# A change to a kernel

A Trainium2 kernel in raw Bass. Each change is traced through the code before it is run; then its result is given, and at the end why.

## The inputs

From the reference program:

~~~python
D_MODEL = 1024
BATCH = 1
SEQ = 1024
DEPTH = 1
CHUNK = 64
D_POOL = D_MODEL // 2
POOL_WINDOWS = (2, 4, 8, 16)
POOL_GROUPS = len(POOL_WINDOWS)
POOL_GC = D_POOL // POOL_GROUPS
D_MLSTM = D_MODEL // 2
N_HEADS = 4
HEAD_DIM = D_MLSTM // N_HEADS
CONV_K = 4
N_GROUPS = 4
EXPERTS_PER_GROUP = 8
N_EXPERTS = N_GROUPS * EXPERTS_PER_GROUP
TOP_K = 2
D_EXPERT = D_MODEL // 2
MOE_BLOCK = 128
EPS = 1e-6
SPLIT_SIZES = (D_POOL, D_MLSTM, D_MLSTM, D_MLSTM, D_MLSTM, N_HEADS, N_HEADS, D_MODEL, D_MODEL)
N_IN = sum(SPLIT_SIZES)
DEPTH_2 = 2
D_INNER = 2 * D_MODEL
N_BRANCH = 4
BRANCH_W = D_INNER // N_BRANCH
HGRN_HEADS = 4
RET_HEADS = 4
RET_DECAY_EXP0 = 5.0
ROPE_BASE = 10000.0
SSM_HEAD_DIM = 64
SSM_HEADS = BRANCH_W // SSM_HEAD_DIM
SSM_GROUPS = 2
SSM_STATE = 128
SSM_CONV = 4
SSM_CONV_CH = BRANCH_W + 2 * SSM_GROUPS * SSM_STATE
SSM_DT_MIN = 0.001
SSM_DT_MAX = 0.1
GLA_HEADS = 4
GLA_KEY_W = BRANCH_W // 2
GLA_LOWRANK = 16
GLA_GATE_TEMP = 16.0
def setup_inputs(seed=0):
    out = dict(first_inputs(seed))
    for name, value in second_inputs(seed + 1).items():
        if name != "x":
            out[name + "_2"] = value
    return out
def setup_inputs(seed=0):
    import zlib
    import numpy as np
    out = dict(_drawn_inputs(seed))
    spreads = {}
    factors = {'b_rg': 8.0, 'ssm_a_log_2': 3.661, 'ssm_d_2': 8.0, 'ssm_norm_g_2': 2.908}
    for name, (base, spread) in spreads.items():
        noise = np.random.default_rng([zlib.crc32(name.encode()), seed]).standard_normal(out[name].shape)
        drawn = base * np.exp(spread * noise) if base else spread * noise
        out[name] = jnp.asarray(drawn.astype(out[name].dtype))
    for name, factor in factors.items():
        out[name] = (out[name] * factor).astype(out[name].dtype)
    return out
~~~

## The kernel

This version passes the check below. Parts that the changes do not touch are left out, as marked.

~~~python
from contextlib import ExitStack
import numpy as np
import concourse.bass as bass
from concourse import mybir
F32 = mybir.dt.float32
F32R = mybir.dt.float32r
I32 = mybir.dt.int32
U32 = mybir.dt.uint32
ALU = mybir.AluOpType
ACT = mybir.ActivationFunctionType
AX = mybir.AxisListType.X
EPS = 1e-6
NT = 20
NB = 48
BIG = 1.0e4
# ... lines 16 to 22 stand in the diff
      "dskip": 90, "bgk": 94, "lb0": 96, "lb1": 100, "fin": 104}
P2N = 112
SHARED = {
    "gate_rows": "rows fabs flog fcum ig_rel wi_log em_log kw_log sp_log m_scan fmix lb_dif vec",
# ... lines 27 to 32 left out
    "routing": "route router diag_g row_scale logits gates dest block_e n_blocks tab_ix tab_gate hot",
# ... lines 34 to 48 left out
    "rest": "h_lo y_lo wo_lo h_scaled mg_lo",
    "expert_sums": "xT_turn gu_half gu_mm hT2_turn yo_half yo_mm",
    "expert_acts": "xT_hi we_hi gate_silu yb",
# ... lines 52 to 55 left out
class Marks:
    def __init__(self):
        self.sem, self.n, self.place, self.dry = {}, {}, {}, True
    def up(self, signal, *key, by=1):
        name = HOME.get(signal, signal)
        n = self.n[name] = self.n.get(name, 0) + by
        assert not self.dry or (signal,) + key not in self.place
        self.place[(signal,) + key] = n
        return self.sem.get(name), by
    def at(self, signal, *key):
        if self.dry:
            return None, 1
        return self.sem[HOME.get(signal, signal)], self.place[(signal,) + key]
class Room:
    def __init__(self, pieces):
        self.free = [(p, ()) for p in pieces]
        self.has, self.was, self.low = {}, {}, 0
    def take(self, *key):
        self.take_piece(self.free[0][0], *key)
    def take_piece(self, piece, *key):
        ends = dict(self.free)[piece]
# ... lines 77 to 80 left out
    def give(self, key, *ends):
        self.free.append((self.has[key], ends))
# ... lines 83 to 115 left out
def build(nc, d, out):
    ctx = ExitStack()
    with ctx:
        def sb(name, shape, dt=F32):
            return ctx.enter_context(nc.sbuf_tensor(name, shape, dt))
# ... lines 121 to 134 left out
        CT = sb("CT", [128, C_END])
        RM = sb("RM", [128, 1024])
        LM = sb("LM", [128, 7 * 64], I32)
        PV = sb("PV", [128, P1N + 2 * P2N])
        SM = sb("SM", [128, 256])
        MD = sb("MD", [128, 80])
        LB = sb("LB", [128, 12])
        GK = sb("GK", [16, 512])
# ... lines 143 to 149 stand in the diff
        yd = nc.dram_tensor("y_scratch", (2, 2048, 1024), F32, kind="Internal").ap()
        marks = Marks()
        up, at = marks.up, marks.at
        wa = Room(range(NT))
# ... lines 154 to 157 left out
        def tl(*key):
            i = wa.has[key]
            return WA[:, i * 1024:(i + 1) * 1024]
# ... lines 161 to 163 left out
        def ps(*key):
            return bank_aps[banks.has[key]]
        def free(e, room, *key):
            for end in room.was[key]:
                e.wait_ge(*at(*end))
# ... lines 169 to 171 left out
        ident = CT[:, C_ID:C_ID + 128]
        ones = CT[:, C_ONE:C_ONE + 128]
        posm = CT[:, C_POSM:C_POSM + 128]
        negm = CT[:, C_NEGM:C_NEGM + 128]
        strict = CT[:, C_STR:C_STR + 128]
        iota = CT[:, C_IOTA:C_IOTA + 128]
        eps = CT[:, C_EPS:C_EPS + 1]
        ident8 = CT[0:8, C_ID:C_ID + 8]
# ... lines 180 to 342 left out
        def tensor_turned_back(t, c):
            t.wait_ge(*at("ya_sum", c))
            for i in range(2):
                free(t, banks, "yT", c, i)
                for q in range(4):
                    o = t.transpose(ps("yT", c, i)[:, q * 128:(q + 1) * 128],
                                    tl("ya", c, 0)[:, (4 * i + q) * 128:(4 * i + q + 1) * 128], ident)
# ... lines 350 to 357 stand in the diff
                xs = X[:, 4 * i:4 * i + 4, c * 128:(c + 1) * 128]
                v.wait_ge(*at("yT_mm", c, i))
                v.tensor_tensor(xs, xs, ps("yT", c, i).rearrange("p (m t) -> p m t", t=128), ALU.add).then_inc(*up("x_moe", c, i))
        FIRST = 32
# ... lines 362 to 364 left out
        def moe_plan():
# ... lines 366 to 376 left out
            brief("table", end=("tab_gate",))
            for nm, key, end in (("hot", ("PL",), ("dest",)), ("places", ("wrt",), ("hT_turn", 7, 1))):
# ... lines 379 to 383 left out
            for k in range(2):
                wa.give(("hot", k), ("tab_mm", k))
                wa.give(("places", k), ("tab_mm", k))
# ... lines 387 to 392 left out
            for j in range(FIRST + 1):
# ... lines 394 to 416 left out
                if 0 < j < FIRST:
# ... lines 418 to 422 left out
            loose.free = [(n, ends) for n, ends in loose.free if n > 4]
            for j in range(FIRST, NB):
# ... lines 425 to 440 left out
            wa.give(("r3",), ("yb", NB - 1, 1))
            for room, base in ((loose, 10), (rounds, 0)):
                for n, ends in room.free:
                    if n >= base:
                        for i in range(2):
                            wa.free.append((pair_tile[room is rounds, n] + i, ends))
            wss.free.append((2, dict(loose.free)[5]))
            stored = ((f"yb_out{NB % 2}", NB - 2), (f"yb_out{(NB - 1) % 2}", NB - 1))
            wa.free = [(i, ends + stored) for i, ends in wa.free]
            for c in range(8):
                for k in range(2):
                    wa.take("ya", c, k)
            wa.take("r", ("l", 0))
            banks.take("rms", ("l", 0), 0)
            for c in range(8):
                wa.give(("ya", c, 1), ("ya_sum", c))
                wa.give(("ya", c, 0), ("yT_mm", c, 1))
# ... lines 458 to 465 left out
        def routing_room():
# ... lines 467 to 470 left out
            for i in sorted((i for i in order if i + 1 in order), key=lambda i: max(order[i], order[i + 1])):
                if len(chosen) < 10 and not {i, i + 1} & chosen:
                    chosen |= {i, i + 1}
                    n = len(chosen) // 2 - 1
                    ends = dict(wa.free)
                    if n < 4:
                        rounds.free.append((n, ends[i] + ends[i + 1]))
# ... lines 478 to 497 left out
        def loose_pieces():
            r, w = dict(raws.free), dict(wss.free)
            for n, ends in enumerate((r[0], r[0] + r[1], r[1], w[0], w[1], w[2])):
                loose.free.append((n, ends))
# ... lines 502 to 513 left out
        def expert_start(j):
            wa.take("xr", j)
            for i in range(2):
                brief("xT", j, i, end=("xT_lo", j, i))
            wa.give(("xr", j), ("xT_turn", j, 1))
# ... lines 519 to 524 left out
        def expert_end(j):
            for i in range(2):
                brief("yo", j, i, end=("yb", j, i))
            wa.give(("hid", j), ("yo_mm", j))
            loose.give(("wd", j, 0), ("yo_half", j))
            loose.give(("wd", j, 1), ("yo_mm", j))
            wa.take("yb", j)
            wa.give(("yb", j), (f"yb_out{j % 2}", j))
        def raw_piece(*key):
            return piece_aps[loose.has[key]]
        def piece_sem(*key):
            return f"expert_weights{loose.has[key]}"
        def rounded(j, p):
            i = pair_tile[True, rounds.has["wg", j, p]]
            return WAR[:, i * 1024:(i + 2) * 1024]
        def rest_of(j, p):
            return rest_aps[loose.has["wg", j, p]]
        def skip_rest(e, was):
            for name, n in was.items():
                if marks.n[name] > n:
                    if n:
                        e.wait_ge(marks.sem.get(name), n)
                    e.sem_inc(marks.sem.get(name), marks.n[name] - n)
        def extra_blocks(e, blocks, block, names, j=FIRST):
            if j < NB:
                was = {name: marks.n.get(name, 0) for name in names}
                with e.If(blocks > j):
                    block(j)
                    extra_blocks(e, blocks, block, names, j + 1)
                with e.Else():
                    skip_rest(e, was)
        RT = {}
        def views():
            if "gl" in RT:
                return RT
            R, r3, EH = tl("R"), tl("r3"), tl("EH")
            tab = r3[:, 256:912]
# ... lines 562 to 567 left out
                w = R[:, o:o + n]
                RT[nm] = w.rearrange("p (c n) -> p c n", n=inner) if inner else w
                o += n
            RT.update(GT=r3[:, 0:16].rearrange("p (k c) -> p k c", k=2), ex=r3[:, 16:24], den=r3[:, 24:32],
# ... lines 572 to 578 stand in the diff
                free(s, loose, *key)
                s.dma_start(raw_piece(*key), src).then_inc(*up(piece_sem(*key), *key, by=16))
            def up_and_gate(j):
                for p in range(4):
# ... lines 583 to 589 left out
            for j in range(FIRST):
                if j + 2 < FIRST:
# ... lines 592 to 594 left out
            V = views()
            s.wait_ge(*at("n_blocks"))
            s.wait_ge(*at("block_e"))
            blocks = s.value_load(V["NBK"][0:1, 0:1], min_val=FIRST, max_val=NB)
            def block(j):
                e = s.value_load(V["BI"][0:1, j - FIRST:j - FIRST + 1], min_val=0, max_val=31)
                def matrix(nm):
                    return d[nm][0] if marks.dry else d[nm][bass.ds(e, 1)].rearrange("o p n -> p (o n)")
                for p in range(4):
                    load_piece(("wg", j, p), matrix(("weg", "weu")[p % 2])[:, p // 2 * 2048:(p // 2 + 1) * 2048])
                for p in range(2):
                    load_piece(("wd", j, p), matrix("wed")[:, p * 2048:(p + 1) * 2048])
            extra_blocks(s, blocks, block, [f"expert_weights{n}" for n in range(11)])
# ... lines 608 to 618 left out
        def vector_router(v):
# ... lines 620 to 622 left out
            v.tensor_tensor(w, w, g.unsqueeze(2).broadcast_to([128, 8, 36]), ALU.mult).then_inc(*up("router"))
            vector_diagonal(v, 0)
        def vector_diagonal(v, n):
# ... lines 626 to 630 left out
            v.tensor_tensor(o.rearrange("p (k n) -> p k n", n=128), ident.unsqueeze(1).broadcast_to([128, 4, 128]),
                            g.unsqueeze(2).broadcast_to([128, 4, 128]), ALU.mult).then_inc(*up("diag_g", n))
# ... lines 633 to 674 left out
        def moe_scalar(a):
            V = views()
            def row(c):
# ... lines 678 to 688 left out
                a.dma_start(h2d[c * 128:(c + 1) * 128, :], tl("stg", c)).then_inc(*up(f"h2_out{c // 2}", c, by=16))
# ... lines 690 to 705 left out
                a.activation(half(tl("hid", j), 0), ps("gate", j), ACT.Silu).then_inc(*up("gate_silu", j))
            def close(j):
                yb = tl("yb", j)
                free(a, wa, "yb", j)
# ... lines 710 to 719 stand in the diff
            start(0)
            a.wait_ge(*at("tab_gate"))
            for j in range(FIRST + 1):
                if j + 1 < FIRST:
                    scalar_expert_split(a, j + 1, 0)
                    scalar_expert_split(a, j + 1, 1)
                if j < FIRST:
                    gate(j)
                if j + 1 < FIRST:
                    start(j + 1)
                    scalar_expert_split(a, j + 1, 2)
                    scalar_expert_split(a, j + 1, 3)
                if j:
# ... lines 733 to 746 stand in the diff
                scalar_chunk_square(a, c)
            scalar_first_root(a, 0)
            for c in (4, 5):
                scalar_chunk_square(a, c)
        def moe_tensor(t):
            V = views()
# ... lines 753 to 765 left out
            for j in range(8):
                n = 8 - j
                o = t.matmul(b[:, (j + 1) * 32:288].rearrange("p (c n) -> p c n", n=32), ones,
                             OH[:, j * 32:(j + 1) * 32].unsqueeze(1).broadcast_to([128, n, 32]), start=False, stop=j == 7)
# ... lines 770 to 772 left out
            free(t, banks, "table")
# ... lines 774 to 776 left out
                    o = t.matmul(ps("table")[:, 0:96], c8(tl("hot", k))[:, c, :], tl("places", k)[:, c * 96:(c + 1) * 96],
                                 start=(k, c) == (0, 0), stop=(k, c) == (1, 7))
                o.then_inc(*up("tab_mm", k))
            def start(j):
                t.wait_ge(*at(gsem(j), "xr", j))
# ... lines 782 to 825 left out
            for j in range(FIRST + 1):
# ... lines 827 to 830 left out
                if j + 1 < FIRST:
# ... lines 832 to 834 left out
            blocks = t.value_load(V["NBK"][0:1, 0:1], min_val=FIRST, max_val=NB)
            def block(j):
                start(j)
                hidden(j)
                turn(j)
                close(j)
            extra_blocks(t, blocks, block, ["expert_sums"])
# ... lines 842 to 850 left out
        def gsem(j):
            return f"gathered{j % 8}" if j < FIRST else f"gathered_block{j}"
        def moe_gpsimd(g):
            V = views()
            g.wait_ge(*at("tab_ix"))
            for n in range(4):
                g.wait_ge(*at(f"h2_out{n}", 2 * n + 1))
            def block(j):
                free(g, wa, "xr", j)
# ... lines 860 to 886 stand in the diff
            w = tl("wrt")
            blk = CT[:, C_BLK:C_BLK + 32]
            free(v, wa, "r3")
            v.tensor_scalar(far, blk, 31.0 * 128.0, None, ALU.subtract).then_inc(*up("route", "far"))
# ... lines 891 to 897 left out
            v.tensor_tensor(V["L"], ps("logit")[:, 0:288].rearrange("p (c n) -> p c n", n=36),
                            V["rcol"].unsqueeze(2).broadcast_to([128, 8, 36]), ALU.mult).then_inc(*up("route", "scaled"))
            v.wait_ge(*at("route", "scaled"))
            v.tensor_tensor(V["L"], V["L"], w[:, 288:324].unsqueeze(1).broadcast_to([128, 8, 36]), ALU.add).then_inc(*up("logits"))
            v.wait_ge(*at("logits"))
            def first_max(vals, n, mx, oh, ix, tag):
                io = iota[:, 0:n].unsqueeze(1).broadcast_to([128, 8, n])
                v.tensor_reduce(mx, vals, AX, ALU.max).then_inc(*up("route", tag, 0))
                v.wait_ge(*at("route", tag, 0))
                v.tensor_tensor(oh, vals, mx.unsqueeze(2).broadcast_to([128, 8, n]), ALU.is_lt).then_inc(*up("route", tag, 1))
                v.wait_ge(*at("route", tag, 1))
                v.scalar_tensor_tensor(out=oh, in0=oh, scalar=1000.0, in1=io, op0=ALU.mult, op1=ALU.add).then_inc(*up("route", tag, 2))
                v.wait_ge(*at("route", tag, 2))
                v.tensor_reduce(ix, oh, AX, ALU.min).then_inc(*up("route", tag, 3))
                v.wait_ge(*at("route", tag, 3))
                v.tensor_tensor(oh, io, ix.unsqueeze(2).broadcast_to([128, 8, n]), ALU.is_equal).then_inc(*up("route", tag, 4))
# ... lines 914 to 916 left out
            v.tensor_tensor(xx, el, goh.unsqueeze(3).broadcast_to([128, 8, 4, 8]), ALU.mult).then_inc(*up("route", "xx"))
            v.wait_ge(*at("route", "xx"))
            v.tensor_reduce(es, xx.rearrange("p c g n -> p c n g"), AX, ALU.add).then_inc(*up("route", "es"))
# ... lines 920 to 922 left out
            v.scalar_tensor_tensor(out=e2, in0=oh1, scalar=-3.0e38, in1=es, op0=ALU.mult, op1=ALU.add).then_inc(*up("route", "e2"))
            v.wait_ge(*at("route", "e2"))
            first_max(e2, 8, m2, oh2, V["i2"], "e2")
            v.tensor_tensor(o12, oh1, oh2, ALU.add).then_inc(*up("route", "o12"))
            EH = V["EH"]
# ... lines 928 to 933 left out
            v.tensor_tensor(V["ge"], gl, V["gm"].unsqueeze(2).broadcast_to([128, 8, 4]), ALU.subtract).then_inc(*up("route", "ge"))
            GT, ex, den = V["GT"], V["ex"], V["den"]
            v.tensor_tensor(ex, m2, m1, ALU.subtract).then_inc(*up("route", "ex"))
# ... lines 937 to 943 left out
            v.tensor_scalar(den, ex, 1.0, None, ALU.add).then_inc(*up("route", "den"))
# ... lines 945 to 955 left out
            v.tensor_scalar(ci, b[:, 256:288], 127.0, None, ALU.add).then_inc(*up("route", "ci"))
            v.wait_ge(*at("route", "ci"))
            v.tensor_scalar(ci, ci, 7, None, ALU.arith_shift_right).then_inc(*up("route", "cs"))
            v.wait_ge(*at("route", "cs"))
            v.tensor_scalar(pad, ci, -1.0, 0.0, ALU.add, ALU.max).then_inc(*up("route", "pad"))
            v.wait_ge(*at("route", "pad"))
            v.tensor_tensor_scan(pend, ones[:, 0:32], pad, 0.0, ALU.mult, ALU.add).then_inc(*up("route", "pend"))
            v.wait_ge(*at("route", "pend"))
            v.tensor_tensor(poff, pend, pad, ALU.subtract).then_inc(*up("route", "poff"))
# ... lines 965 to 975 left out
            v.tensor_tensor(rk.rearrange("p (c n) -> p c n", n=32), b[:, 0:256].rearrange("p (c n) -> p c n", n=32),
                            blk.unsqueeze(1).broadcast_to([128, 8, 32]), ALU.add).then_inc(*up("route", "rk"))
            v.wait_ge(*at("route", "rk"))
            v.tensor_tensor(rk, rk, jump, ALU.add).then_inc(*up("route", "place"))
            v.wait_ge(*at("route", "place"))
            DS, DI = V["DS"], V["DI"]
            x = PL[:, 256:768]
            v.tensor_tensor(x.rearrange("p (k n) -> p k n", k=2), rk.unsqueeze(1).broadcast_to([128, 2, 256]),
                            EH[:, 0:512].rearrange("p (k n) -> p k n", k=2), ALU.mult).then_inc(*up("route", "pl"))
            v.wait_ge(*at("route", "pl"))
            v.tensor_reduce(DS, x.rearrange("p (c n) -> p c n", n=32), AX, ALU.add).then_inc(*up("route", "ds"))
            v.wait_ge(*at("route", "ds"))
            v.tensor_scalar(DI, DS, 1.0, None, ALU.mult).then_inc(*up("dest"))
            v.wait_ge(*at("dest"))
            v.tensor_scalar(V["sh"], DI, 7, None, ALU.arith_shift_right).then_inc(*up("route", "sh"))
# ... lines 991 to 997 left out
            for k in range(2):
                hot, places = c8(tl("hot", k)), tl("places", k)[:, 0:768].rearrange("p (c n) -> p c n", n=96)
                jj = EH[:, k * 384:(k + 1) * 384].rearrange("p (c n) -> p c n", n=48)
                pb, jb = (V[nm][:, 8 * k:8 * k + 8].unsqueeze(2) for nm in ("pb", "jb"))
                v.tensor_tensor(jj, iota[:, 0:48].unsqueeze(1).broadcast_to([128, 8, 48]), jb.broadcast_to([128, 8, 48]),
                                ALU.is_equal).then_inc(*up("route", "jj", k))
                free(v, wa, "hot", k)
# ... lines 1005 to 1016 stand in the diff
            w_ = BE[:, 0:512].rearrange("p (j e) -> p j e", e=32)
            v.tensor_tensor(w_, pend.unsqueeze(1).broadcast_to([128, 16, 32]), iota[:, 0:16].unsqueeze(2).broadcast_to([128, 16, 32]),
                            ALU.is_le).then_inc(*up("route", "le"))
            v.wait_ge(*at("route", "le"))
            v.tensor_reduce(BE[:, 512:528], w_, AX, ALU.add).then_inc(*up("route", "be"))
# ... lines 1022 to 1032 left out
                v.tensor_tensor(hid, hid, ps("up", j), ALU.mult).then_inc(*up("hid", j))
# ... lines 1034 to 1040 left out
            for j in range(FIRST + 1):
                if j + 1 < FIRST:
# ... lines 1043 to 1053 left out
            blocks = v.value_load(V["NBK"][0:1, 0:1], min_val=FIRST, max_val=NB)
            def block(j):
                start(j)
                for p in range(4):
                    vector_expert_split(v, j, p)
                gate(j)
                turn(j)
# ... lines 1061 to 1072 left out
        KIND = "ssgghhhhrrrr"
        PLACE = (0, 1, 0, 1, 0, 1, 2, 3, 0, 1, 2, 3)
# ... lines 1075 to 1131 left out
        def k_ready(U):
            kind = KIND[U % 12]
# ... lines 1134 to 1171 left out
        def sync_raw(s, layer, m):
            src = SRC[layer][m][0]
            free(s, raws, "raw", layer, m)
            s.dma_start(raw(layer, m)[:, 0:src.shape[1]], src).then_inc(*up(raw_sem(layer, m), layer, m, by=16))
# ... lines 1176 to 1284 left out
        def sync_emit(s, U, n, ready):
            i = BRANCH[U % 12] + n
            if i not in (6, 7):
                s.wait_ge(*at(*ready))
                s.dma_start(yd[U // 12, i * 128:(i + 1) * 128, :], tl("y", U, n)).then_inc(*up(f"y{i}", U // 12, "store", by=16))
# ... lines 1290 to 1311 left out
        def tensor_states(t, U):
            t.wait_ge(*at("copied", "v", owner(U), 3))
            for i in range(2):
                free(t, banks, "kv", U, i)
                t.wait_ge(*at("turned", U, i))
                for c in range(4 * i, min(4 * i + 4, 7)):
                    for n in range(count(U)):
                        rows = head_rows(U, n)
# ... lines 1320 to 1341 left out
        def tensor_outputs(t, U, n, qd, masked):
            P, s, rows = tl("P", U, n), tl("s", U), head_rows(U, n)
# ... lines 1344 to 1409 left out
        def vector_finish(v, U):
            kind, layer, place = KIND[U % 12], U // 12, PLACE[U % 12]
# ... lines 1412 to 1503 left out
        def tensor_decay(t, U):
# ... lines 1505 to 1510 left out
            for c in range(8):
                for n in N:
                    rows = head_rows(U, n)
# ... lines 1514 to 1518 left out
            def products(l):
# ... lines 1520 to 1524 left out
                for c in range(8):
                    for n in N:
                        rows = head_rows(U, n)
# ... lines 1528 to 1800 left out
        def sync_prep_r(s, U):
            if PLACE[U % 12] == 0:
                for n in range(4):
                    free(s, wa, "rc", U // 12, n)
                for n in range(4):
                    s.dma_start(tl("rc", U // 12, n), d["rot"][n]).then_inc(*up("rc_in", U // 12, n, by=16))
# ... lines 1807 to 1864 left out
        def vector_core_r(v, U):
# ... lines 1866 to 1873 left out
            for i in range(2):
                v.wait_ge(*at("scores", U, 0, i))
                v.tensor_tensor(c8(half(tl("P", U, 0), i)), c8(ps("base", U, 0, i)),
                                dm[:, h * 128:(h + 1) * 128].unsqueeze(1).broadcast_to([128, 4, 128]), ALU.mult).then_inc(
                    *up("rmask", U, i))
            free(v, wa, "qd", U)
            v.tensor_tensor(c8(tl("qd", U)), c8(tl("ro", U, 0)), qk[:, h * 128:(h + 1) * 128].unsqueeze(1).broadcast_to([128, 8, 128]),
# ... lines 1881 to 1887 left out
        M = "m"
# ... lines 1889 to 1901 left out
        def mixer_start_plan():
# ... lines 1903 to 1905 left out
            wa.take("r", M)
            for k in range(8):
                wa.take("sq", M, k)
# ... lines 1909 to 1921 stand in the diff
                    s.dma_start(X[:, k, i * 512:(i + 1) * 512], d["xT"][k * 128:(k + 1) * 128, i * 512:(i + 1) * 512]).then_inc(
                        *up(x_sem(k, i), "x_in", i, by=16))
            for dst, nm in ((PV, "pv"), (CT, "ct")):
                s.dma_start(dst[:, :], d[nm]).then_inc(*up("consts", nm, by=16))
# ... lines 1926 to 1930 left out
            for dst, nm in ((RM, "rm"), (LM, "lm")):
                s.dma_start(dst[:, :], d[nm]).then_inc(*up("masks", nm, by=16))
            s.dma_start(MD[:, 64:72], d["cT"]).then_inc(*up("c_in", by=16))
# ... lines 1934 to 1941 left out
        def mixer_start_scalar(a):
# ... lines 1943 to 1952 left out
            def round_(k, i):
                hs = slice(i * 512, (i + 1) * 512)
                a.wait_ge(*at("h_scaled", M, k, i))
# ... lines 1956 to 1965 left out
        def mixer_start_vector(v):
            def scale(k, i):
                hs = slice(i * 512, (i + 1) * 512)
                v.scalar_tensor_tensor(out=tl("h", M, k)[:, hs], in0=X[:, k, hs], scalar=p1("g_mix", k), in1=tl("r", M)[:, hs],
                                       op0=ALU.mult, op1=ALU.mult).then_inc(*up("h_scaled", M, k, i))
            def rest(k, i):
                hs = slice(i * 512, (i + 1) * 512)
                v.wait_ge(*at("h_scaled", M, k, i))
# ... lines 1974 to 2071 left out
            yield from plan_pass(M, tile_no("rows"), lambda i: ("rows", i))
        def vector_rows(v):
            n = tile_no("rows")
# ... lines 2075 to 2086 left out
            scalar_split(a, M, tile_no("rows") + 1)
# ... lines 2088 to 2096 left out
        def vector_row_sums(v):
# ... lines 2098 to 2123 left out
            v.tensor_tensor(c8(W_), mp[:, 0:8].unsqueeze(2).broadcast_to([4, 8, 128]), c8(mt), ALU.subtract).then_inc(*up("wi_log"))
# ... lines 2125 to 2132 left out
        def scalar_row_exps(a):
            W_, EM, KW, sp = tl("mw")[32:36, :], tl("em")[0:4, :], tl("kw")[0:4, :], SM[0:4, 16:24]
            a.wait_ge(*at("kw_log"))
            a.activation(KW, KW, ACT.Exp, bias=CT[0:4, C_LNS:C_LNS + 1]).then_inc(*up("kw_exp"))
# ... lines 2137 to 2193 left out
        def vector_head(v, h):
# ... lines 2195 to 2203 left out
            if h == 0:
                ev, fp4 = tl("lse")[0:4, :], tl("fp")[0:4, :]
                free(v, wa, "lse")
                v.wait_ge(*at("rows", 1))
# ... lines 2208 to 2320 left out
        def scalar_core(a, h):
            E, sq = tl("E", M, h), tl("zsq", h)
            den, rr = SM[:, 160:168], SM[:, 176:184]
            if h == 0:
                a.wait_ge(*at("sm_mm"))
                a.activation(SM[:, 32:160], ps("sm")[:, 0:128], ACT.Copy).then_inc(*up("copied", "sm"))
            for i in range(2):
                a.wait_ge(*at("mdif", h, i))
                a.activation(half(E, i), half(E, i), ACT.Exp, scale=-1.0, bias=CT[:, C_LNS:C_LNS + 1]).then_inc(*up("eexp", h, i))
# ... lines 2330 to 2344 left out
        def vector_core(v, h):
# ... lines 2346 to 2365 left out
            for i in range(2):
                v.wait_ge(*at("m_turn", h, i))
                v.tensor_tensor(c8(half(KE, i)), c8(ps("m_turn", h, i)),
                                kwT[:, 4 * i:4 * i + 4, h].unsqueeze(2).broadcast_to([128, 4, 128]), ALU.mult).then_inc(
# ... lines 2370 to 2401 left out
            for b in range(3):
                cs = bank_chunks(b)
                v.tensor_tensor(c8(z)[:, cs[0]:cs[-1] + 1, :], by_chunk(ps("o", h, b), len(cs))[:, :, 0:128],
                                rr[:, cs[0]:cs[-1] + 1].unsqueeze(2).broadcast_to([128, len(cs), 128]), ALU.mult).then_inc(
# ... lines 2406 to 2470 left out
        def vector_pool(v):
# ... lines 2472 to 2477 left out
            def windows(gi):
# ... lines 2479 to 2494 left out
                v.tensor_tensor(cur[:, 0:wn], cur[:, 0:wn], CT[:, C_PCNT + gi * 16:C_PCNT + gi * 16 + wn], ALU.mult).then_inc(
# ... lines 2496 to 2516 left out
        def sync_pool(s):
            free(s, wa, "wpool")
            s.dma_start(tl("wpool")[:, 0:512], d["wpool"]).then_inc(*up("wpool", by=16))
# ... lines 2520 to 2633 left out
        def vector_quarter(v, m, x):
            n, w = x // 4, tl("wq", x)
            acc = half(tl("acc", m), n % 2)
            v.wait_ge(*at(f"expert_weights{x % AHEAD}", "wq", x))
# ... lines 2638 to 2693 left out
        def mixer_sync(s):
            mixer_start_sync(s)
            step_all(sync_mixer_values(s, 0), sync_pass(s, M, tile_no("rows")))
# ... lines 2697 to 2702 left out
            for k in range(8):
                s.dma_start(X[:, k, :], d["xT"][k * 128:(k + 1) * 128, :]).then_inc(*up(x_sem(k), "x_again", by=16))
            free(s, wa, "wrt")
            s.dma_start(tl("wrt")[:, 0:324], d["wrt"]).then_inc(*up("wrt", by=16))
# ... lines 2707 to 2713 left out
            step_all(tensor_mixer_values(t, 0), tensor_pass(t, M, tile_no("rows")))
# ... lines 2715 to 2794 left out
                        vector_row_scale(v, 0)
                    if i and m == 7:
                        vector_diagonal(v, 1)
# ... lines 2798 to 2809 stand in the diff
        def first_tiles(U):
            return [number(U, nm) for nm in ("rows", "x0", "x1")]
        def plan_first(U):
# ... lines 2813 to 2862 left out
        def scalar_first(a, U):
            layer, tiles = U // 12, first_tiles(U)
            for i in range(2):
                for x, (_, n) in enumerate(tiles):
# ... lines 2867 to 2885 left out
                    if (i, x) == (1, 1):
# ... lines 2887 to 2889 left out
                        a.activation(SM[0:8, 224:225], p2(layer, "alog")[0:8, :], ACT.Exp).then_inc(*up("aneg", layer))
# ... lines 2891 to 2931 left out
        def sync_first(s, U):
            layer, tiles = U // 12, first_tiles(U)
            for i in range(2):
                for x in range(3):
# ... lines 2936 to 2939 left out
                    elif (i, x) == (1, 2) and layer == 0:
                        s.wait_ge(*at("rms", "mid"))
                        s.dma_start(rd, tl("r", "mid")).then_inc(*up("r_out", by=16))
# ... lines 2943 to 3034 left out
        def vector_prep_s(v, U):
# ... lines 3036 to 3039 left out
            for n in range(2 if first else 0, 4):
# ... lines 3041 to 3044 left out
                if first and n == 2:
# ... lines 3046 to 3049 left out
                    v.tensor_scalar(E8, D8, SM[0:8, 224:225], -1.0, ALU.mult, ALU.mult).then_inc(*up("vec", "da", layer))
# ... lines 3051 to 3186 left out
        def vector_core_s(v, U):
# ... lines 3188 to 3198 left out
            for n in range(2):
# ... lines 3200 to 3212 left out
                v.tensor_tensor(v2.rearrange("p (c z e) -> p c z e", z=2, e=64), v1.rearrange("p (c z e) -> p c z e", z=2, e=64),
                                wT[:, :, 2 * j_:2 * j_ + 2].unsqueeze(3).broadcast_to([128, 8, 2, 64]), ALU.mult).then_inc(
                    *up("v2", U, n))
                for z in range(2):
                    h = 2 * j_ + z
                    P = tl("P", U, n, z)
# ... lines 3219 to 3261 left out
        def gpsimd_core_s(g, U):
            layer = U // 12
            if PLACE[U % 12] == 0:
                g.wait_ge(*at("cu", layer))
                g.dma_start(cd[layer, 0], tl("cu", layer)[0:8, :]).then_inc(*up("cu_out", layer, by=16))
                g.wait_ge(*at("ecu", layer))
                g.dma_start(cd[layer, 1], tl("sE", layer)[0:8, :]).then_inc(*up("ecu_out", layer, by=16))
            g.wait_ge(*at("cu_out", layer))
            for n in range(2):
# ... lines 3271 to 3282 left out
                for z in range(2):
                    g.dma_start(tl("tmp", U, n)[z * 64:(z + 1) * 64, :],
                                cd[layer, 1, h + z:h + z + 1, :].broadcast_to([64, 1024])).then_inc(*up("decay_rows", U, n, z, by=16))
# ... lines 3286 to 3497 left out
        def sync_input(s, layer, i):
            for k in range(8):
                s.wait_ge(*at(*x_ready(layer, k, i)))
                s.dma_start(xd[k * 128:(k + 1) * 128, token_half(i)], X[:, k, token_half(i)]).then_inc(*up(f"x_out{i}", layer, k, by=16))
        def scalar_input(a, layer, i):
            md = MD[:, layer * 32:layer * 32 + 32]
            a.wait_ge(*at(*(("op_mm", 0, i, 15, 7) if layer else ("yo_mm", NB - 1))))
            for k in range(8):
                a.wait_ge(*at("h_scaled", layer, k, i))
                a.activation(HH[:, k, token_half(i)], h_of(layer, k, i), ACT.Identity, bias=md[:, k:k + 1]).then_inc(
                    *up("h_hi", layer, k, i))
        def vector_input(v, layer, i):
            md = MD[:, layer * 32:layer * 32 + 32]
            def rest(k):
                v.wait_ge(*at("h_scaled", layer, k, i))
# ... lines 3513 to 3575 left out
        def output_sync(s, layer):
            def load_w(i, p):
                free(s, raws, "wo", layer, i, p)
                n = raws.has["wo", layer, i, p]
                s.dma_start(RAW[:, n, 0:2048], d["wo2"][layer, ORDER[2 * p] // 2]).then_inc(*up(f"raw{n}", "wo", layer, i, p, by=16))
            def load_y(q):
                i, j = load_key(q)
                free(s, wa, "yl", layer, i, j)
                for z in range(2):
                    b = ORDER[2 * j + z]
                    s.wait_ge(*at(f"y{b}", layer, "store"))
# ... lines 3587 to 3598 left out
            if layer == 0:
                free(s, wa, "rb")
                s.wait_ge(*at("r_out"))
                s.dma_start(tl("rb"), rd).then_inc(*up("r_back", by=16))
            for m in range(8):
                s.dma_start(X[:, m, :], xd[m * 128:(m + 1) * 128, :]).then_inc(*up("x_back", layer, m, by=16))
# ... lines 3605 to 3613 left out
        def result_sync(s, layer, i):
            if layer == 0:
                sync_input(s, 1, i)
            else:
                for k in range(8):
                    s.wait_ge(*at("normed", "fin", k, i))
                    s.dma_start(out[k * 128:(k + 1) * 128, token_half(i)], X[:, k, token_half(i)]).then_inc(*up("stored", k, i, by=16))
# ... lines 3621 to 3743 left out
                plan_split(1, 0)
            plan_units(layer)
            output_plan(layer)
        def layer_sync(s, layer):
# ... lines 3748 to 3753 stand in the diff
            else:
                sync_split(s, 1, 0)
            sync_input(s, layer, 1)
            units("sync", s, layer, finish=sync_finish)
# ... lines 3758 to 3771 left out
        def bounds_vector(v, step):
            dl, e = SM[:, 240:244], [SM[:, 228 + 4 * n:232 + 4 * n] for n in range(2)]
# ... lines 3774 to 3784 left out
        def bounds_scalar(a):
            a.wait_ge(*at("lb_dif"))
            a.activation(LB[:, 8:12], SM[:, 240:244], ACT.Sigmoid, scale=-1.0).then_inc(*up("lb_sig"))
            for n in range(2):
                scalar_logsig(a, ("lb", n), SM[:, 228 + 4 * n:232 + 4 * n])
# ... lines 3790 to 3793 left out
        def sync_program(s):
            mixer_sync(s)
            s.dma_start(GK[:, :], d["gk"]).then_inc(*up("small_in", "gk", by=16))
# ... lines 3797 to 3800 left out
            s.wait_ge(*at("stored", 7, 1))
        def vector_program(v):
            v.wait_ge(*at("consts", "ct"))
# ... lines 3804 to 3808 left out
        def scalar_program(a):
            a.wait_ge(*at("consts", "ct"))
# ... lines 3811 to 3814 left out
            for k in range(8):
                a.wait_ge(*at("x_new", 1, k, 1))
                scalar_square(a, "fin", k, 1)
            scalar_root(a, "fin", 1)
# ... lines 3819 to 3825 stand in the diff
                    if KIND[U % 12] == "s":
                        gpsimd_core_s(g, U)
                    else:
                        for n in range(count(U)):
                            if U % 12 < 11:
                                gpsimd_norm(g, U, n)
        def tensor_program(t):
            t.wait_ge(*at("consts", "ct"))
# ... lines 3834 to 3845 left out
        block = ctx.enter_context(nc.Block())
        @block.sync
        def _(e):
            sync_program(e)
        @block.vector
        def _(e):
            vector_program(e)
        @block.scalar
        def _(e):
            scalar_program(e)
        @block.gpsimd
        def _(e):
            gpsimd_program(e)
        @block.tensor
        def _(e):
            tensor_program(e)
def constants():
    p = np.arange(128)
    s, t = p[:, None], p[None, :]
    ct = np.zeros((128, C_END), np.float32)
    ct[:, C_ID:C_ID + 128] = s == t
    ct[:, C_ONE:C_ONE + 128] = 1.0
    ct[:, C_CAUS:C_CAUS + 128] = s <= t
    ct[:, C_POSM:C_POSM + 128] = np.where(s <= t, 0.0, BIG)
# ... lines 3870 to 3876 stand in the diff
    ct[:, C_PM] = p < 64
    ct[:, C_EPS] = EPS
    ct[:, C_LNS] = np.log(INV_SQRT_128)
    ct[:, C_PM + 1] = p >= 64
# ... lines 3881 to 3883 left out
    for l in range(7):
        B, h = 2 << l, 1 << l
        tt = (np.arange(128 // B)[:, None] * B + h + np.arange(h)[None, :]).ravel()[None, :]
        lm[:, l, :] = (s // B == tt // B) & (s % B < h)
    rot = np.zeros((4, 128, 1024), np.float32)
    inv = np.float32(10000.0) ** (-np.arange(0, 128, 2, dtype=np.float32) / np.float32(128))
    ang = (np.arange(1024, dtype=np.float32)[None, :] * inv[:, None]).astype(np.float32).astype(np.float64)
# ... lines 3891 to 3898 left out
    return ct, rm, lm.reshape(128, 448), rot
def kernel(**inputs):
# ... lines 3901 to 3910 left out
    ct, rm, lm, rot = constants()
# ... lines 3912 to 3919 left out
    a["w1m"] = np.stack([np.concatenate([fm(np.concatenate([w[:, 2568 + m * 128:2568 + (m + 1) * 128],
                                                            w[:, 3592 + m * 128:3592 + (m + 1) * 128]], axis=1)),
                                         fm(f["w_br_a"][0][:, m * 128:(m + 1) * 128]), fm(f["w_br_b"][0][:, m * 128:(m + 1) * 128])],
                                        axis=1) for m in range(8)])
# ... lines 3924 to 3962 left out
        return np.stack([g(W[l]) for l in range(n2)])
# ... lines 3964 to 3970 left out
    a["w2s"] = both(lambda w: fm(np.concatenate([w[:, 5632:5640], gap, w[:, 7176:7192], np.zeros((1024, 80), np.float32)],
                                                axis=1)))
# ... lines 3973 to 3991 left out
~~~

## The check

Each version is built for the chip and then run in the instruction-level simulator with its race detector on. The run must end, and the outputs must be finite and agree with the reference within bounds. A version can fail by a data race, a semaphore race, a deadlock, NaN or inf, wrong values, a read of memory that it has not written, or a refusal by the build. The simulator fills memory that was never written with NaN and refuses most reads of bytes that still belong to an earlier tile.

## Change 1, to the kernel above

~~~diff
--- before.py
+++ after.py
@@ -16,7 +16,7 @@
 INV_SQRT_128 = float(128 ** -0.5)
 WINDOWS = (2, 4, 8, 16)
 C_ID, C_ONE, C_CAUS, C_POSM, C_NEGM, C_STR, C_IOTA, C_TOK, C_BLK = 0, 128, 256, 384, 512, 640, 768, 896, 904
-C_PCNT, C_PM, C_EPS, C_LNS, C_END = 952, 1016, 1018, 1019, 1020
+C_PCNT, C_PM, C_EPS, C_LNS, C_TOK2, C_END = 952, 1016, 1018, 1019, 1020, 1028
 P1 = {"g_mix": 0, "g_ffn": 8, "g_final": 16, "g_head": 24, "pscale": 28, "convq": 32, "convk": 48, "b_i": 64, "b_f": 65}
 P1N = 66
 P2 = {"norm_g": 0, "b_ada": 8, "hg": 32, "rg": 36, "sg": 40, "gg": 44, "convw": 48, "convb": 80, "dtb": 88, "alog": 89,
@@ -143,7 +143,7 @@
         ones_rounded = sb("OR", [128, 128], F32R)[:, :]
         bank_aps = [ctx.enter_context(nc.psum_tensor(f"ps{i}", [128, 512], F32))[:, :] for i in range(8)]
         h2d = nc.dram_tensor("h2_scratch", (1024, 1024), F32, kind="Internal").ap()
-        ybd = nc.dram_tensor("yb_scratch", (NB * 128, 1024), F32, kind="Internal").ap()
+        ybd = nc.dram_tensor("yb_scratch", (2048, 1024), F32, kind="Internal").ap()
         xd = nc.dram_tensor("x_scratch", (1024, 1024), F32, kind="Internal").ap()
         rd = nc.dram_tensor("r_scratch", (128, 1024), F32, kind="Internal").ap()
         cd = nc.dram_tensor("decay_scratch", (2, 2, 8, 1024), F32, kind="Internal").ap()
@@ -350,8 +350,7 @@
                 o.then_inc(*up("yT_mm", c, i))
         def vector_added(v, c):
             ya, yb = tl("ya", c, 0), tl("ya", c, 1)
-            for k in range(2):
-                v.wait_ge(*at(f"gathered{(2 * c + k) % 8}", "ya", c, k))
+            v.wait_ge(*at(f"gathered{c}", "ya", c, 1))
             v.tensor_tensor(ya, ya, yb, ALU.add).then_inc(*up("ya_sum", c))
         def vector_moved(v, c):
             for i in range(2):
@@ -572,7 +571,7 @@
                       cnt=r3[:, 32:64].bitcast(I32), pad=r3[:, 64:96], pend=r3[:, 96:128], poff=r3[:, 128:160],
                       sh=r3[:, 160:176].bitcast(I32), jb=r3[:, 176:192], pb=r3[:, 192:208], far=r3[:, 208:240],
                       BI=SM[:, 144:160].bitcast(I32), DS=SM[:, 192:208], DI=SM[:, 208:224].bitcast(I32),
-                      NBK=SM[:, 225:226].bitcast(I32), TI=tab[:, 0:48].bitcast(I32), tab=tab)
+                      NBK=SM[:, 225:226].bitcast(I32), TI=tab[:, 0:48].bitcast(I32), SI=r3[:, 912:960].bitcast(I32), tab=tab)
             return RT
         def moe_sync(s):
             def load_piece(key, src):
@@ -710,10 +709,6 @@
                 a.wait_ge(*at("yo_mm", j))
                 for i in range(2):
                     a.activation(half(yb, i), ps("yo", j, i), ACT.Identity, scale=V["tab"][:, 48 + j:49 + j]).then_inc(*up("yb", j, i))
-                if j >= 2:
-                    a.wait_ge(*at(f"yb_out{j % 2}", j - 2))
-                a.wait_ge(*at("yb", j, 1))
-                a.dma_start(ybd[j * 128:(j + 1) * 128, :], yb).then_inc(*up(f"yb_out{j % 2}", j, by=16))
             scalar_expert_split(a, 0, 2)
             scalar_expert_split(a, 0, 3)
             bounds_scalar(a)
@@ -733,14 +728,12 @@
                     close(j - 1)
             blocks = a.value_load(V["NBK"][0:1, 0:1], min_val=FIRST, max_val=NB)
             def block(j):
-                if j == FIRST:
-                    a.wait_ge(*at("zeroed"))
                 start(j)
                 for p in range(4):
                     scalar_expert_split(a, j, p)
                 gate(j)
                 close(j)
-            extra_blocks(a, blocks, block, ["expert_acts", "yb_out0", "yb_out1"])
+            extra_blocks(a, blocks, block, ["expert_acts"])
             for _, n in first_tiles(0):
                 scalar_split(a, 0, n)
             for c in range(4):
@@ -860,27 +853,35 @@
                 if 8 <= j < FIRST:
                     g.wait_ge(*at(gsem(j - 8), "xr", j - 8))
                 g.indirect_dma_start(out=tl("xr", j), out_offset=None, in_=h2d, in_offset=bass.IndirectOffsetOnAxis(
-                    ap=V["TI"][:, j:j + 1].bitcast(U32), axis=0)).then_inc(*up(gsem(j), "xr", j, by=16))
-            for j in range(FIRST):
-                block(j)
+                    ap=V["TI"][:, j:j + 1].bitcast(U32), axis=0), bounds_check=1023, oob_is_err=False).then_inc(
+                    *up(gsem(j), "xr", j, by=16))
+            def store(j):
+                g.wait_ge(*at("yb", j, 1))
+                if j >= 2:
+                    g.wait_ge(*at(f"yb_out{j % 2}", j - 2))
+                g.indirect_dma_start(out=ybd, out_offset=bass.IndirectOffsetOnAxis(ap=V["SI"][:, j:j + 1].bitcast(U32), axis=0),
+                                     in_=tl("yb", j), in_offset=None, bounds_check=2047, oob_is_err=False).then_inc(
+                    *up(f"yb_out{j % 2}", j, by=16))
+            for j in range(FIRST + 2):
+                if j < FIRST:
+                    block(j)
+                if j >= 2:
+                    store(j - 2)
             g.wait_ge(*at("n_blocks"))
             blocks = g.value_load(V["NBK"][0:1, 0:1], min_val=FIRST, max_val=NB)
-            extra_blocks(g, blocks, block, [])
+            def extra(j):
+                block(j)
+                store(j)
+            extra_blocks(g, blocks, extra, ["yb_out0", "yb_out1"])
+        def sync_turned_back(s):
             for j in (NB - 2, NB - 1):
-                g.wait_ge(*at(f"yb_out{j % 2}", j))
-            g.wait_ge(*at("zeroed"))
-            g.wait_ge(*at("dest"))
+                s.wait_ge(*at(f"yb_out{j % 2}", j))
+            rows = ybd.rearrange("(c p k) n -> c k p n", p=128, k=2)
             for c in range(8):
+                s.wait_ge(*at(gsem(FIRST - 8 + c), "xr", FIRST - 8 + c))
                 for k in range(2):
-                    q = 2 * c + k
-                    free(g, wa, "ya", c, k)
-                    if q < 8:
-                        g.wait_ge(*at(gsem(FIRST - 8 + q), "xr", FIRST - 8 + q))
-                    else:
-                        g.wait_ge(*at(f"gathered{q % 8}", "ya", c - 4, k))
-                    g.indirect_dma_start(out=tl("ya", c, k), out_offset=None, in_=ybd, in_offset=bass.IndirectOffsetOnAxis(
-                        ap=V["DI"][:, k * 8 + c:k * 8 + c + 1].bitcast(U32), axis=0)).then_inc(
-                        *up(f"gathered{q % 8}", "ya", c, k, by=16))
+                    free(s, wa, "ya", c, k)
+                    s.dma_start(tl("ya", c, k), rows[c, k]).then_inc(*up(f"gathered{c}", "ya", c, k, by=16))
         def moe_vector(v):
             V = views()
             gl, el, goh, es, far = (V[nm] for nm in ("gl", "el", "goh", "es", "far"))
@@ -1005,12 +1006,15 @@
                 v.tensor_tensor(hot, iota.unsqueeze(1).broadcast_to([128, 8, 128]), pb.broadcast_to([128, 8, 128]), ALU.is_equal)
                 free(v, wa, "places", k)
                 v.wait_ge(*at("route", "jj", k))
-                v.tensor_tensor(places[:, :, 0:48], jj, CT[:, C_TOK:C_TOK + 8].unsqueeze(2).broadcast_to([128, 8, 48]), ALU.mult)
+                tok = (C_TOK, C_TOK2)[k]
+                v.tensor_tensor(places[:, :, 0:48], jj, CT[:, tok:tok + 8].unsqueeze(2).broadcast_to([128, 8, 48]), ALU.mult)
                 v.tensor_tensor(places[:, :, 48:96], jj, GT[:, k, :].unsqueeze(2).broadcast_to([128, 8, 48]), ALU.mult).then_inc(
                     *up("hot", k))
             bounds_vector(v, 1)
             v.wait_ge(*at("tab_mm", 1))
-            v.tensor_scalar(V["TI"], ps("table")[:, 0:48], 1.0, None, ALU.mult).then_inc(*up("tab_ix"))
+            v.tensor_scalar(V["SI"], ps("table")[:, 0:48], -1.0, None, ALU.add).then_inc(*up("route", "si"))
+            v.wait_ge(*at("route", "si"))
+            v.tensor_scalar(V["TI"], V["SI"], 1, None, ALU.arith_shift_right).then_inc(*up("tab_ix"))
             v.tensor_scalar(V["tab"][:, 48:96], ps("table")[:, 48:96], 1.0, None, ALU.mult).then_inc(*up("tab_gate"))
             v.tensor_scalar(V["NBK"], pend[:, 31:32], 32.0, None, ALU.add).then_inc(*up("n_blocks"))
             BE = V["tab"][:, 128:656]
@@ -1909,13 +1913,11 @@
                 wa.take("h", M, k)
             for i in range(2):
                 brief("rms", M, i, end=("rms_ln", M, i))
-            wa.take("zero")
             for k in range(8):
                 wa.give(("sq", M, k), ("sq_summed", M, k, 1))
             for k in range(8):
                 wa.give(("h", M, k), ("h_lo", M, k, 1))
             wa.give(("r", M), ("h_scaled", M, 7, 1))
-            wa.give(("zero",), ("zeroed",))
         def mixer_start_sync(s):
             def x_half(i):
                 for k in range(8):
@@ -2798,12 +2800,6 @@
         def vector_rest(v, k):
             v.wait_ge(*at("mg_hi", k))
             v.tensor_tensor(tl_rounded("mg", k), tl("mg", k), HH[:, k, :].bitcast(F32), ALU.subtract).then_inc(*up("mg_lo", k))
-        def mixer_gpsimd(g):
-            g.memset(tl("zero"), 0.0).then_inc(*up("zero"))
-            g.wait_ge(*at("zero"))
-            g.wait_ge(*at("h_scaled", M, 7, 1))
-            g.dma_start(ybd[4096:6144, :].rearrange("(j p) n -> p j n", p=128),
-                        tl("zero").unsqueeze(1).broadcast_to([128, NB - 32, 1024])).then_inc(*up("zeroed", by=16))
         def channel(U, n):
             g = PLACE[U % 12]
             return (4 + g, 6 + g, 2 * g, 1 + 2 * g)[n]
@@ -3748,6 +3744,7 @@
             sync_raw(s, layer, 0)
             sync_raw(s, layer, 1)
             if layer == 0:
+                sync_turned_back(s)
                 for _, n in first_tiles(0):
                     sync_split(s, 0, n)
                 sync_input(s, 0, 0)
@@ -3819,7 +3816,6 @@
         def gpsimd_program(g):
             g.wait_ge(*at("consts", "ct"))
             g.tensor_copy(ones_rounded, ones).then_inc(*up("ones_rounded"))
-            mixer_gpsimd(g)
             moe_gpsimd(g)
             for layer in range(2):
                 for U in range(12 * layer, 12 * layer + 12):
@@ -3870,7 +3866,8 @@
     ct[:, C_NEGM:C_NEGM + 128] = np.where(s <= t, 0.0, -BIG)
     ct[:, C_STR:C_STR + 128] = s < t
     ct[:, C_IOTA:C_IOTA + 128] = t
-    ct[:, C_TOK:C_TOK + 8] = s + 128 * np.arange(8)[None, :]
+    ct[:, C_TOK:C_TOK + 8] = 2 * (s + 128 * np.arange(8)[None, :]) + 1
+    ct[:, C_TOK2:C_TOK2 + 8] = ct[:, C_TOK:C_TOK + 8] + 1
     ct[:, C_BLK:C_BLK + NB] = 128 * np.arange(NB)[None, :]
     for g in range(4):
         ct[:, C_PCNT + 16 * g:C_PCNT + 16 * g + 16] = 1.0 / np.minimum(np.arange(16) + 1, 2 << g)
~~~

### Trace

1. The diff in order.
   - CT grows 1020 to 1028 columns (C_TOK2).
   - `ybd` shrinks from 6144 to 2048 rows.
   - `vector_added` waits once, on `gathered{c}` for ya(c,1).
   - SI appears at r3[:, 912:960].
   - The scalar `close` loses its yb store. The scalar block loses the `zeroed` wait, and its skip list loses yb_out0/1.
   - GPSIMD gathers get a bounds check. GPSIMD now scatters yb to `ybd` on yb_out0/1.
   - `sync_turned_back` loads ya by plain DMA on sync, incrementing `gathered{c}`.
   - Token codes become 2*tok+1+k, with SI = code-1 and TI = SI>>1.
   - The `zero` tile, its memset and its DMA go.
   - `layer_sync` calls `sync_turned_back`; constants change.

2. Are the codes right? Tables for k=0 and k=1 accumulate in one PSUM range, and an occupied place receives one term. Token 0 gives 1 or 2, so SI is 0 or 1 and TI is 0. Token 1023 with k=1 gives 2048, so SI is 2047 and TI is 1023. An empty place gives 0, so SI and TI are -1, which as U32 exceeds both bounds and is skipped under `oob_is_err=False`. `v.wait_ge(*at("route", "si"))` orders SI before the shift. The codes are small integers in fp32, so they are exact.

3. Is row order kept? `"(c p k) n -> c k p n"` with p=128, k=2 puts (c,p,k) at row 2*(128c+p)+k, which equals SI. The 2048 assignments cover the 2048 rows once each. The Trainium skill's DMA page asks that scatter indices be unique within one DMA, and occupied places are. Two scatters in flight name different rows.

4. Does SI overlap anything, and does it live long enough? `tab = r3[:, 256:912]` ends where SI begins, and 960 is below 1024. r3 is given at ("yb", NB-1, 1), while store(47) reads SI after that. However, `wa.free = [(i, ends + stored) ...]` afterwards adds yb_out of 46 and 47 to every free tile, so reuse waits for the scatters. This closes.

5. Skipped rows of xr keep older bytes. Each token row turns into its own column, and its yb row is not stored. The history of those slots lies in left-out lines.

6. Does interleaving stores with gathers block at run time? GPSIMD trip J issues block(J), then store(J-2). Scalar writes yb(J-2) by `close(j - 1)` at j=J-1, after start(J), whose gather has already been issued. First trips: block 0, block 1, then block 2 and store 0; last trips: store 30, store 31. In the extra blocks, block(j) precedes store(j), and yb(j) follows from that gather. The instruction order alone admits no cycle.

7. Removed waits. Scalar's waits on yb_out and yb go to `store`. Increments of yb_out0/1 now come from GPSIMD only, and its `extra_blocks` list carries both names, so a skipped tail is still paid. `zeroed` protected rows 4096 onward, which no longer exist.

8. Which counts do `gathered0..7` receive? In execution, GPSIMD raises gathered0 for blocks 0, 8, 16, 24 to 16, 32, 48, 64. Sync then waits for block 24, and by the count alone its two loads would make 96. Requiring 96 would cover both loads.

9. Are those the numbers emitted? `up` computes `n = self.n[name] = self.n.get(name, 0) + by` and stores it in `place`. The value is therefore a count in program-emission order across all engines, not in run-time order. The block functions stand in the order sync, vector, scalar, gpsimd, tensor. Before the change GPSIMD alone incremented `gathered`, so emission and execution agreed. Now sync also does, and it is emitted first.

10. Run the counts for gathered0. `sync_program` calls up for ya(0,0): 16, and ya(0,1): 32. Later `gpsimd_program` calls up for xr 0: 48, xr 8: 64, xr 16: 80, xr 24: 96. `tensor_program`, emitted last, contains `t.wait_ge(*at(gsem(j), "xr", j))`, so start(0) waits for gathered0 >= 48.

11. Can the semaphore reach 48 first? Gather 0 brings it to 16. GPSIMD's gather 8 is preceded by `g.wait_ge(*at(gsem(j - 8), "xr", j - 8))`, which also wants 48 for xr 0. Even before that, store(0) at trip 2 needs yb(0), which needs tensor start(0). Sync's two loads, the missing 32, stand behind the waits for yb_out of 46 and 47. The needed increments are all behind the wait that lacks them.

12. Could the dry pass rescue the values? Its order lies in left-out lines. `up` overwrites `place` when not dry too, so tensor, emitted after gpsimd, reads the later values. Had the dry pass used another order, sync's own `at` values would change, but the tensor wait for xr 0 would still include the 32 already counted from sync. A reset of `n` before the real emission does not help, since sync is emitted first within that emission.

13. Other semaphores passing between engines: yb_out moved whole from scalar to GPSIMD and stays with one engine, so its counts hold. `zero` and `zeroed` have no remaining user in the printed lines.

14. Weighing. The addressing, the SI lifetime and the store interleave hold. The fault met first is certain on every schedule: tensor waits for gathered0 >= 48 after the first gather while only 16 can arrive, GPSIMD then stalls on yb(0), and sync stalls on the final stores. The forecast is a hang at the first expert block, with the left-out emission code as the remaining doubt.

Verdict before the run: it deadlocks (chance of passing: 9 in 100).

### Result

The version deadlocked.

~~~text
DeadlockException: Deadlock detected!
simulate(): machine quiescent with 12 timeline(s) still parked — deadlock:
  Core 0: ACT waits for PE, PE waits for PL, PL waits for ACT.
  The program has branches, so an instruction said to be still to come may never run.
  Core 0: ACT is stuck at I-8431 (Activation, kernel.py:701): expert_sums (Sem233) is 0 and must be >= 1. PE I-16576 (Matmult, kernel.py:778) would add 1, but comes 4 instructions after I-16572, where PE is stuck; 351 more instructions would add to it.
  Core 0: PE is stuck at I-16572 (EventSemaphore, just before kernel.py:778): gathered0 (Sem135) is 16 and must be >= 48. PL I-12207 (DMACopy, kernel.py:855) would add 16, but comes 28 instructions after I-12157, where PL is stuck; 4 more instructions would add to it.
  Core 0: PL is stuck at I-12157 (RegisterMove, just before kernel.py:862): expert_act
~~~

## Trying a fix

Steps 9 to 11 found it: PE's wait for gathered0 at 48 includes 32 counted for sync's loads, leaving 16 from gather 0. PL and ACT follow; PL's line is cut. Issuing all eight `gathered{c}` pairs from GPSIMD restores matching orders without new semaphores.

~~~diff
--- before.py
+++ after.py
@@ -874,13 +874,12 @@
                 store(j)
             extra_blocks(g, blocks, extra, ["yb_out0", "yb_out1"])
-        def sync_turned_back(s):
             for j in (NB - 2, NB - 1):
-                s.wait_ge(*at(f"yb_out{j % 2}", j))
+                g.wait_ge(*at(f"yb_out{j % 2}", j))
             rows = ybd.rearrange("(c p k) n -> c k p n", p=128, k=2)
             for c in range(8):
-                s.wait_ge(*at(gsem(FIRST - 8 + c), "xr", FIRST - 8 + c))
+                g.wait_ge(*at(gsem(FIRST - 8 + c), "xr", FIRST - 8 + c))
                 for k in range(2):
-                    free(s, wa, "ya", c, k)
-                    s.dma_start(tl("ya", c, k), rows[c, k]).then_inc(*up(f"gathered{c}", "ya", c, k, by=16))
+                    free(g, wa, "ya", c, k)
+                    g.dma_start(tl("ya", c, k), rows[c, k]).then_inc(*up(f"gathered{c}", "ya", c, k, by=16))
         def moe_vector(v):
             V = views()
@@ -3745,5 +3744,4 @@
             sync_raw(s, layer, 1)
             if layer == 0:
-                sync_turned_back(s)
                 for _, n in first_tiles(0):
                     sync_split(s, 0, n)
~~~

The gathers now count 16, 32, 48 and 64 on each `gathered{c}`, and the two plain loads bring it to 96, in both emission and execution order. The scatters and plain loads remain. No semaphore or tile is added. The remaining risks were hidden by the hang: stale or unwritten `xr` rows after skipped gathers, and the detector's view of two scatters into `ybd` in flight. They leave substantial doubt. Chance of passing: 66 in 100.

The patched version stopped with an error in the simulator.

~~~text
RuntimeError: Attempt to update semaphore #196 yb_out0 but it's being used by a software dma
~~~

### A second try, on top of the first

The first fault is gone: the run no longer stops on gathered0, and one it hid now shows. Change 1 made `store` raise yb_out0 and yb_out1 by `indirect_dma_start` on GPSIMD, a software DMA. It also named both in GPSIMD's `extra_blocks`, where `skip_rest` raises them by `e.sem_inc` if blocks are skipped. The message refuses such an update of #196 yb_out0. This repair puts the stores on a semaphore that no skip touches, and has yb_out raised by instructions only. `gsem(j)` serves: it belongs to GPSIMD's DMAs and has no skip. The store adds 16 after gather j; GPSIMD waits for that and adds 1 to yb_out, whose total per parity becomes 24. Waiting at once, not two blocks later, keeps a `yb` tile's release independent of later blocks. No new semaphore is taken.

~~~diff
--- before.py
+++ after.py
@@ -858,9 +858,9 @@
             def store(j):
                 g.wait_ge(*at("yb", j, 1))
-                if j >= 2:
-                    g.wait_ge(*at(f"yb_out{j % 2}", j - 2))
                 g.indirect_dma_start(out=ybd, out_offset=bass.IndirectOffsetOnAxis(ap=V["SI"][:, j:j + 1].bitcast(U32), axis=0),
                                      in_=tl("yb", j), in_offset=None, bounds_check=2047, oob_is_err=False).then_inc(
-                    *up(f"yb_out{j % 2}", j, by=16))
+                    *up(gsem(j), "yb", j, by=16))
+                g.wait_ge(*at(gsem(j), "yb", j))
+                g.sem_inc(*up(f"yb_out{j % 2}", j))
             for j in range(FIRST + 2):
                 if j < FIRST:
~~~

Both yb_out semaphores are now raised only by `sem_inc`, so the skip may raise them too. `gathered0` counts gather, store, gather, store to 128, then two loads to 160, all in GPSIMD order; each store has landed before gather j + 8 shares its semaphore. Each yb_out total of 24 is reached whether blocks run or are skipped. Stale `xr` rows and the skipped indices remain a risk, as the outputs have not yet been compared. Chance of passing: 77 in 100.

The patched version passed the check.

The patched version passed, so wait counts and skips now agree; it was not run on a chip. It cures both faults but adds order: GPSIMD waits out every scatter, blocks 0 to 31 included, though only the tail can be skipped. Leaving the earlier stores without that wait would need their completion on a semaphore that the skip does not raise. It gives up stores overlapping later gathers, and sync's issue of the ya loads. The kept `gsem(FIRST - 8 + c)` wait is now redundant. The second try was not run without the first.

## Why change 1 failed

A wait number is fixed by the order in which increments are emitted, as `up` in `n = self.n[name] = self.n.get(name, 0) + by` shows. It holds at run time only if the increments it counts can arrive without the wait being passed first, and no uncounted increment can stand in for one of them. Before the change GPSIMD alone raised the gather semaphores, in one program order. The change had sync's two loads counted first, although they can come only last. A chip would be harmed too: the wait can never be met, and the Trainium skill's hang page lists unsatisfiable semaphore waits as a cause of hangs.

The second fault has its own rule: the check refuses a `sem_inc` of a semaphore while it is being used by a software DMA. Before the change the yb stores were issued by the scalar engine, whose DMAs take the hardware path, so the skip could raise `yb_out0` and `yb_out1`. The change moved both the stores and the skip to GPSIMD. The message does not name the refused instruction; the skip's `sem_inc` is the only one in the printed lines that raises `yb_out0`. Whether a chip would be harmed by that second mix was not tested.

The trace in hindsight. The forecast was right about the hang. Steps 9 to 11 decided it and hold.

Step 7 is wrong on one point: it took a skipped tail to be "still paid" because GPSIMD's list carries both yb_out names. That update was refused once the hang was gone. Step 13's "its counts hold" looked at the numbers only and missed that the stores had passed from a hardware to a software DMA.

Step 14's "sync stalls on the final stores" is unsupported by the message, which does not name sync; `moe_sync` has earlier waits. Step 5 rested on left-out lines about xr's history; the patched version passed with those gathers unchanged. Step 12 reasoned without the emission code, and the result settles that doubt.

To carry over. When a change lets a second engine increment a semaphore whose wait numbers are counted at emission, compare the order in which the engine programs are emitted with the order in which those increments can happen at run time. When a change moves a DMA to another engine, check also what else updates its semaphore.
